# A change to a kernel

A Trainium2 kernel in Tile. Each change is traced through the code before it is run; then its result is given, and at the end why.

## The inputs

From the reference program:

~~~python
D_MODEL = 1024
BATCH = 1
SEQ = 1024
DEPTH = 2
GRID_W = 64
CTX_LEN = 256
MIX_WIDTH = D_MODEL
N_MIXERS = 4
GROUP_WIDTH = MIX_WIDTH // N_MIXERS
HEAD_DIM = 64
RWKV_HEADS = GROUP_WIDTH // HEAD_DIM
DECAY_LORA = 64
ICLR_LORA = 64
GATE_LORA = 128
READ_COLS = GATE_LORA + GROUP_WIDTH
STATE_COLS = 2 * GROUP_WIDTH + 2 * DECAY_LORA + 2 * ICLR_LORA
RWKV_COLS = READ_COLS + STATE_COLS
POOL_WINDOWS = (2, 4, 8, 16)
POOL_GROUP_DIM = GROUP_WIDTH // len(POOL_WINDOWS)
FOURIER_GROUPS = 4
FOURIER_GROUP_DIM = GROUP_WIDTH // FOURIER_GROUPS
CONV_WIDTH = 31
N_IN = RWKV_COLS + GROUP_WIDTH + GROUP_WIDTH + 2 * GROUP_WIDTH
D_FF = -(-8 * D_MODEL // (3 * 256)) * 256
RMS_EPS = 1e-6
GN_EPS = 64e-5
LN_EPS = 1e-5
POS_BASE = 10000.0
kernel_name = 'hybrid_rwkv7_pool_fnet_conformer_dit'
~~~

The reference program's inputs, by name, type and shape:

~~~text
x: float32 [1, 1024, 1024]
c: float32 [1, 1024]
ctx: float32 [1, 256, 1024]
c_ctx: float32 [1024]
w_mod: float32 [2, 1024, 6144]
b_mod: float32 [2, 6144]
norm1_g: float32 [2, 1024]
norm2_g: float32 [2, 1024]
w_in: float32 [2, 1024, 2176]
w_out: float32 [2, 1024, 1024]
rwkv_mu_prev: float32 [2, 1152]
rwkv_mu_next: float32 [2, 1152]
rwkv_w0: float32 [2, 2, 256]
rwkv_w2: float32 [2, 2, 64, 256]
rwkv_a0: float32 [2, 2, 256]
rwkv_a2: float32 [2, 2, 64, 256]
rwkv_g2: float32 [2, 128, 256]
rwkv_k_k: float32 [2, 256]
rwkv_k_a: float32 [2, 256]
rwkv_r_k: float32 [2, 4, 64]
rwkv_gn_w: float32 [2, 256]
rwkv_gn_b: float32 [2, 256]
pool_w: float32 [2, 4, 64, 64]
pool_scale: float32 [2, 256]
fourier_w: float32 [2, 256, 256]
conv_dw_w: float32 [2, 31, 256]
conv_dw_b: float32 [2, 256]
conv_ln_g: float32 [2, 256]
conv_ln_b: float32 [2, 256]
conv_pw: float32 [2, 256, 256]
ffn_w_in: float32 [2, 1024, 5632]
ffn_w_out: float32 [2, 2816, 1024]
final_norm_g: float32 [1024]
~~~

## The kernel

This version passes the check below. Parts that the changes do not touch are left out, as marked.

~~~python
import math
from contextlib import contextmanager
import numpy as np
import concourse.bass as bass
from concourse import mybir
F32 = mybir.dt.float32
F32R = mybir.dt.float32r
AF = mybir.ActivationFunctionType
ALU = mybir.AluOpType
PSUM = bass.MemoryType.PSUM
DRAM = bass.MemoryType.DRAM
L = 2
D = 1024
T = 1024
TC = 256
NK = 8
NIN = 17
G = 256
NFF = 22
GRID_W = 64
TBS = [("x", 0, 512), ("x", 512, 512), ("c", 0, 256)]
EC = math.exp(-0.5)
PASS = 1e-3 / 2.4
GAPS = 16
MLAG = 5
CLAG = (4, 1, 2)
SIDE = 4000
SOLVE = 4
TAPS = 5
FILL = ((3.3, 1.0, 1.2), (2.6, 0.6, 1.2))
POOL_W = (2, 4, 8, 16)
CB_GL, CB_R, CB_K, CB_V, CB_W, CB_A, CB_POOL, CB_FOUR, CB_CA, CB_CB = 0, 1, 3, 5, 7, 8, 9, 11, 13, 15
PV = [("n1g", 8), ("n2g", 8), ("bmod", 48), ("mup", 9), ("mun", 9), ("w0", 4), ("a0", 4), ("kk", 2), ("ka", 2),
# ... lines 34 to 38 left out
PV_N = _o
CV = [("ident", 128), ("id64", 64), ("ones", 128), ("blk", 128), ("hs", 512), ("mask", 128), ("c64", 128), ("s64", 128), ("pinv", 2),
# ... lines 41 to 45 left out
CV_N = _o
def tile_hybrid_dit(tc, I, out, dbg=None, nlayers=L):
    nc = tc.nc
    from contextlib import ExitStack
    es = ExitStack()
    with es:
        cpool = es.enter_context(tc.tile_pool(name="cpool", bufs=1))
        big = es.enter_context(tc.tile_pool(name="big", bufs=1))
        pps = es.enter_context(tc.tile_pool(name="pps", bufs=1, space=PSUM))
        dr = es.enter_context(tc.tile_pool(name="dr", bufs=1, space=DRAM))
        K = _Kernel(tc, nc, cpool, big, pps, dr, I, out, dbg)
        K.run(nlayers)
class _Kernel:
    NB = {"t2": 73, "f2": 8, "c2": 10, "cp": 2, "m2": 4, "ps": 2, "pb": 2, "pc": 2, "pf": 2}
    NG = 6
    def __init__(s, tc, nc, cpool, big, pps, dr, I, out, dbg):
        s.tc, s.nc, s.cpool, s.big, s.pps, s.dr, s.I, s.out, s.dbg = tc, nc, cpool, big, pps, dr, I, out, dbg
        s.n = s.ngp = s.ndense = 0
    def nm(s, base):
        s.n += 1
        return f"{base}{s.n}"
    def t2(s, dt=F32, tag="t2"):
        return s.big.tile([128, 512], dt, tag=tag, name=s.nm(tag + "_"), bufs=s.NB[tag])
    def f2(s, dt=F32):
        return s.t2(dt, "f2")
    def g(s):
        return s.big.tile([128, 128], F32, tag="g", name=s.nm("g_"), bufs=s.NG)
    def ps(s, tag="ps"):
        return s.pps.tile([128, 512], F32, tag=tag, name=s.nm(tag + "_"), bufs=s.NB[tag])
    def gps(s):
        s.ngp += 1
        return s.ps(("ps", "pc", "pb")[s.ngp % 3])
    def rows(s, nrow, segs, tag="t2"):
        res = [[None, None, None] for _ in range(nrow)]
        for r in res:
            if "x" in segs:
                r[0], r[1] = s.t2(tag=tag), s.t2(tag=tag)
        if "c" in segs:
            for a in range(0, nrow, 2):
                t = s.t2(tag=tag)
                for b in range(min(2, nrow - a)):
                    res[a + b][2] = t[:, b * 256:(b + 1) * 256]
        return res
    def act_row(s, segs):
        r = [None, None, None]
        for i, (seg, o, n) in enumerate(TBS):
            if seg not in segs:
                continue
            if seg == "x":
                r[i] = (s.t2(F32R), s.t2(F32R))
            else:
                t = s.t2(F32R)
                r[i] = (t[:, 0:256], t[:, 256:512])
        return r
    def mm(s, o, l, r, start, stop):
        s.nc.tensor.matmul(o, l, r, start=start, stop=stop)
    @contextmanager
    def low(s, by=40000):
        s.tc.cur_priority += by
        yield
        s.tc.cur_priority -= by
    def dump(s, name, ap, off=0):
        if s.dbg and name in s.dbg:
            w = ap.shape[-1]
            s.nc.sync.dma_start(s.dbg[name][:, off:off + w], ap)
    def lab(s, x):
        s.label = x
        if s.dbg is not None:
            s.dbg.setdefault("_labs", []).append((s.nc.cur_bb.bb.instructions[-1].name, x))
    def consts(s):
        nc = s.nc
        s.fg = s.cpool.tile([128, 8], F32, name="fg")
        s.cc = s.cpool.tile([128, 8, 2], F32, name="cc")
        nc.sync.dma_start(s.cc, s.I["cc"])
        s.sc = s.cpool.tile([128, 8, 2], F32, name="sc")
        nc.scalar.activation(s.sc, s.cc, AF.Silu)
        s.pv = [s.cpool.tile([128, PV_N], F32, name=f"pv{l}") for l in range(L)]
        cv = s.cpool.tile([128, CV_N], F32, name="cv")
        s.C = {n: cv[:, CV_OFF[n]:CV_OFF[n] + w] for n, w in CV}
# ... lines 125 to 128 left out
        s.mod = [s.cpool.tile([128, 2, 48], F32, name=f"mod{l}") for l in range(L)]
        s.dv = []
        for l in range(L):
            d = s.cpool.tile([128, 85], F32, name=f"dv{l}")
            t = s.cpool.tile([128, 9], F32, name=f"dvt{l}")
# ... lines 134 to 136 left out
            nc.vector.tensor_scalar(d[:, 11:13], s.P(l, "kk"), -0.5, None, ALU.mult)
            for j, (n, w) in enumerate((("w0", 4), ("a0", 4), ("ka", 2))):
                nc.vector.tensor_scalar(d[:, 13 + 4 * j:13 + 4 * j + w], s.P(l, n), 0.5, None, ALU.mult)
            nc.vector.tensor_scalar(d[:, 23:85], s.P(l, "dww"), 0.5, None, ALU.mult)
            s.dv.append(d)
        s.A = [s.cpool.tile([128, 2, 2, 8], F32, name=f"A{l}") for l in range(L)]
    def P(s, l, n, j=None):
        o = PV_OFF[n]
        w = dict(PV)[n]
        return s.pv[l][:, o:o + w] if j is None else s.pv[l][:, o + j:o + j + 1]
    def mod_half(s, l, j, half):
        nc = s.nc
        s.lab("mod")
        ps = s.ps("pf")
        for k in range(8):
            w = s.t2(tag="m2")
            nc.sync.dma_start(w, s.I["wmod"][l, 2 * j + half, k // 2][:, (k % 2) * 512:(k % 2 + 1) * 512])
            s.mm(ps[0:2, :], s.sc[:, k, :], w, k == 0, k == 7)
            yield 2048 * PASS
        row = s.t2(tag="m2")
        nc.scalar.copy(row[0:2, :], ps[0:2, :])
        yield 0
        pt = s.ps("pf")
        for b in range(4):
            s.mm(pt[:, 2 * b:2 * b + 2], row[0:2, b * 128:(b + 1) * 128], s.C["ident"][0:2, 0:2], True, True)
        o = j * 8 + half * 4
        nc.vector.tensor_tensor(
            s.mod[l][:, :, o:o + 4],
            pt[:, 0:8].rearrange("p (b t) -> p t b", t=2),
            s.P(l, "bmod")[:, o:o + 4].unsqueeze(1).broadcast_to([128, 2, 4]), ALU.add)
        if j in (1, 4) and half == 1:
            ni = 0 if j == 1 else 1
            g = s.P(l, "n1g" if ni == 0 else "n2g")
            for t in range(2):
                nc.vector.scalar_tensor_tensor(s.A[l][:, t, ni, :], s.mod[l][:, t, j * 8:j * 8 + 8], 1.0, g, ALU.add, ALU.mult)
        yield 2048 * PASS
    def wsplit(s, raw):
        hi, lo = [s.f2(F32R)[:, :raw.shape[-1]] for _ in range(2)]
        s.split(raw, hi, lo)
        return hi, lo
    def wload(s, src, lo=0, hi=1024):
        r = []
        for o in range(lo, hi, 512):
            w = min(512, hi - o)
            raw = s.t2(tag="m2")[:, :w]
            s.nc.sync.dma_start(raw, src[:, o:o + w])
            hl = s.wsplit(raw)
            r += [tuple(x[:, i * 128:(i + 1) * 128] for x in hl) for i in range(w // 128)]
        return r
    def wload2(s, src, cb, f0):
        raw = s.t2(tag="m2")
        s.nc.sync.dma_start(raw.rearrange("p (c n) -> p c n", c=2),
                            src[cb:cb + 2, :, f0 * 128:f0 * 128 + 256].rearrange("c p n -> p c n"))
        hl = s.wsplit(raw)
        return [[tuple(x[:, (2 * c + i) * 128:(2 * c + i + 1) * 128] for x in hl) for i in range(2)] for c in range(2)]
    def gemm(s, ps, w, acts, n):
        last = len(acts) - 1
        for i, ((wh, wl), (ah, al)) in enumerate(zip(w, acts)):
            s.mm(ps[:, :n], wh, ah, i == 0, False)
            s.mm(ps[:, :n], wh, al, False, False)
            s.mm(ps[:, :n], wl, ah, False, i == last)
    def split(s, src, hi, lo):
        nc = s.nc
        nc.scalar.copy(hi, src)
        nc.vector.tensor_tensor(lo, src, hi.bitcast(F32), ALU.subtract)
    def rstd_g(s, parts, n, nch, epscol, heads, ptag, tiles):
        nc = s.nc
        w = n // 4
        lhs = s.C["blk"][:, 48:80] if heads else s.C["ones"][:, 0:32]
        if len(parts) > 2:
            ps = s.ps(ptag)
        for j, a in enumerate(parts):
            sq = tiles(j)
            nc.scalar.activation(sq[:, :n], a, AF.Square)
            if len(parts) > 2:
                for g in range(4):
                    s.mm(ps[32 * g:32 * g + 32, :w], lhs, sq[:, g * w:(g + 1) * w], j == 0, j == len(parts) - 1)
            elif j:
                nc.vector.tensor_tensor(acc[:, :n], acc[:, :n], sq[:, :n], ALU.add)
            else:
                acc = sq
        yield
        if len(parts) <= 2:
            ps = s.ps(ptag)
            for g in range(4):
                s.mm(ps[32 * g:32 * g + 32, :w], lhs, acc[:, g * w:(g + 1) * w], True, True)
        r = tiles(len(parts))
        nc.scalar.activation(r[:, :w], ps[:, :w], AF.Sqrt, bias=s.C["eps"][:, epscol:epscol + 1], scale=1.0 / nch)
        nc.vector.reciprocal(r[:, :w], r[:, :w])
        yield
        yield
        ps = s.ps(ptag)
        for g in range(4):
            s.mm(ps[:, g * w:(g + 1) * w], s.C["hs"][:, g * 128:(g + 1) * 128], r[:, :w], True, True)
        return ps[:, :n]
    def rstd(s, *a):
        g = s.rstd_g(*a)
        while True:
            try:
                next(g)
            except StopIteration as e:
                return e.value
    def norm_tb(s, l, ni, h, tb, act):
        nc = s.nc
        seg, _, n = TBS[tb]
        t = 0 if seg == "x" else 1
        shj = 0 if ni == 0 else 3
        r = s.rstd([h[k][tb] for k in range(NK)], n, D, 0, False, "ps", lambda j: s.t2())
        for k in range(NK):
            hi, lo = act[k][tb]
            sh = s.mod[l][:, t, shj * 8 + k:shj * 8 + k + 1]
            xn = s.t2()
            nc.vector.scalar_tensor_tensor(xn[:, :n], h[k][tb], s.A[l][:, t, ni, k:k + 1], r, ALU.mult, ALU.mult)
            nc.scalar.activation(hi, xn[:, :n], AF.Identity, bias=sh)
            nc.vector.scalar_tensor_tensor(lo, xn[:, :n], sh, hi.bitcast(F32), ALU.add, ALU.subtract)
    def shift(s, l, cb, u, o):
        nc = s.nc
        mp, mn, c0 = s.P(l, "mup", cb), s.P(l, "mun", cb), s.dv[l][:, cb:cb + 1]
        for tb, (seg, _, n) in enumerate(TBS):
            if u[tb] is None:
                continue
            nc.scalar.activation(o[tb], u[tb], AF.Identity, scale=c0)
            nc.vector.scalar_tensor_tensor(o[tb][:, 1:n], u[tb][:, 0:n - 1], mp, o[tb][:, 1:n], ALU.mult, ALU.add)
            nc.vector.scalar_tensor_tensor(o[tb][:, 0:n - 1], u[tb][:, 1:n], mn, o[tb][:, 0:n - 1], ALU.mult, ALU.add)
        if u[0] is not None:
            nc.vector.scalar_tensor_tensor(o[1][:, 0:1], u[0][:, 511:512], mp, o[1][:, 0:1], ALU.mult, ALU.add)
            nc.vector.scalar_tensor_tensor(o[0][:, 511:512], u[1][:, 0:1], mn, o[0][:, 511:512], ALU.mult, ALU.add)
    def dense(s, l, cb, acts, segs, tag="pf"):
        w = s.wload(s.I["win"][l, cb])
        s.u = u = s.rows(1, segs)[0]
        for tb, (seg, _, n) in enumerate(TBS):
            if u[tb] is None:
                continue
            ps = s.ps(tag)
            for i in range(NK):
                ah, al = acts[i][tb]
                wh, wl = w[i]
                s.mm(ps[:, :n], wh, ah, i == 0, False)
                s.mm(ps[:, :n], wh, al, False, False)
                s.mm(ps[:, :n], wl, ah, False, i == NK - 1)
                if i % 2:
                    if i == NK - 1:
                        s.nc.scalar.copy(u[tb], ps[:, :n])
                    yield n * 6 * PASS
    def spill(s, rows, dst):
        for tb, (_, o, n) in enumerate(TBS):
            if rows[tb] is not None:
                s.nc.sync.dma_start(dst[:, 512 * tb:512 * tb + n], rows[tb])
    def rest(s, l, R, acts, segs):
        nc = s.nc
        R.hc, R.pu, R.eo = [], [], {}
        for b in range(2):
            s.lab("conv1")
            yield from s.dense(l, CB_CA + b, acts, segs)
            ua = s.u
            yield from s.dense(l, CB_CB + b, acts, segs)
            for tb in range(3):
                if ua[tb] is not None:
                    nc.scalar.activation(s.u[tb], s.u[tb], AF.Tanh, scale=0.5)
                    nc.vector.scalar_tensor_tensor(ua[tb], s.u[tb], 1.0, ua[tb], ALU.add, ALU.mult)
            d = s.dr.tile([128, 1280], F32, name=s.nm("hc"))
            s.spill(ua, d)
            R.hc.append(d)
        for b in range(2):
            s.lab("pool1")
            yield from s.dense(l, CB_POOL + b, acts, segs)
            d = s.dr.tile([128, 1280], F32, name=s.nm("pu"))
            s.spill(s.u, d)
            R.pu.append(d)
        R.rest1 = True
        for b in range(2):
            s.lab("four1")
            yield from s.dense(l, CB_FOUR + b, acts, segs)
            s.four1(R, b, s.u, segs)
    BLOCKS = [("x", 0, 352), ("x", 352, 352), ("x", 704, 320), ("c", 0, 256)]
    def window(s, src, seg, o, m, halo, tag):
        n, base = (1024, 0) if seg == "x" else (256, 1024)
        w = s.t2(tag=tag)
        lo, hi = max(o - halo, 0), min(o + m + halo, n)
        a, b = lo - o + halo, hi - o + halo
        if a:
            s.nc.gpsimd.memset(w[:, 0:a], 0.0)
        if b < m + 2 * halo:
            s.nc.gpsimd.memset(w[:, b:m + 2 * halo], 0.0)
        s.nc.sync.dma_start(w[:, a:b], src[:, base + lo:base + hi])
        return w
    def conv2(s, l, R, segs, swB, ymix):
        nc = s.nc
        while not R.rest1:
            yield
        for seg, o, m in s.BLOCKS:
            if seg not in segs:
                continue
            a2 = []
            for b in range(2):
                s.lab("conv2")
                w = s.window(R.hc[b], seg, o, m, 15, "c2")
                a, g = s.t2(tag="c2")[:, :m], s.t2(tag="c2")[:, :m]
                tap = lambda j: s.dv[l][:, 23 + b * 31 + j:24 + b * 31 + j]
                nc.vector.tensor_scalar(a, w[:, 15:15 + m], tap(15), s.P(l, "dwb", b), ALU.mult, ALU.add)
                nc.scalar.activation(g, w[:, 14:14 + m], AF.Copy, scale=tap(14))
                yield
                rest = [j for j in range(31) if j not in (14, 15)]
                for q, j in enumerate(rest):
                    if q % 5 in (1, 3):
                        t_ = s.t2(tag="cp")[:, :m]
                        nc.scalar.activation(t_, w[:, j:j + m], AF.Copy, scale=tap(j))
                        nc.gpsimd.tensor_tensor(g, g, t_, ALU.add)
                    else:
                        nc.vector.scalar_tensor_tensor(a, w[:, j:j + m], tap(j), a, ALU.mult, ALU.add)
                    if q % TAPS == TAPS - 1:
                        yield
                nc.vector.tensor_tensor(a, a, g, ALU.add)
                a2.append(a)
            s.weave.start(s.conv3(l, seg, o, m, a2, swB, ymix), tail=True)
    def conv3(s, l, seg, o, m, a2, swB, ymix):
        nc = s.nc
        for _ in range(CLAG[0]):
            yield
        s.lab("conv3")
        ps = s.ps()
# ... lines 358 to 362 left out
        for _ in range(CLAG[1]):
# ... lines 364 to 369 left out
        for _ in range(CLAG[2]):
# ... lines 371 to 378 left out
    def ystore(s, k, o, y, ymix):
        s.nc.sync.dma_start(ymix[k][:, o:o + y.shape[-1]], y)
        s.dump(f"y{k}", y, o)
    def pool(s, l, R, segs, swA, ymix):
        nc = s.nc
        for b in range(2):
            for seg, o, m_ in s.BLOCKS:
                if seg not in segs:
                    continue
                s.lab("pool")
                n = 1024 if seg == "x" else 256
                W = m_ + 16
                up = s.window(R.pu[b], seg, o, m_, 8, "c2")
                a = up[:, 8:8 + m_]
                yield
                cur, tot = up, s.t2(tag="c2")
                tmp = [s.t2(tag="c2"), s.t2(tag="c2")]
                for g in range(2 * b + 2):
                    w = POOL_W[g]
                    hw = w // 2
                    p0 = 0 if g < 2 * b + 1 else 64
                    nxt = tmp[g % 2]
                    m = W - w + 1
                    nc.vector.tensor_tensor(nxt[p0:, 0:m], cur[p0:, 0:m], cur[p0:, hw:hw + m], ALU.add)
                    if g >= 2 * b:
                        q = 64 * (g - 2 * b)
                        st = 8 - hw
                        nc.vector.tensor_tensor(tot[q:q + 64, :m_], nxt[q:q + 64, st:st + m_], nxt[q:q + 64, st + 1:st + 1 + m_], ALU.add)
                    cur = nxt
                yield
                d = tmp[0]
                nc.vector.scalar_tensor_tensor(d[:, :m_], tot[:, :m_], s.C["pinv"][:, b:b + 1], a, ALU.mult, ALU.subtract)
                for e, t in ((0, 0), (1, n - 8)):
                    if not o <= t < o + m_:
                        continue
                    t -= o
                    ct = s.C["pedge"][:, (b * 2 + e) * 8:(b * 2 + e) * 8 + 8]
                    nc.vector.tensor_tensor(d[:, t:t + 8], tot[:, t:t + 8], ct, ALU.mult)
                    nc.vector.tensor_tensor(d[:, t:t + 8], d[:, t:t + 8], a[:, t:t + 8], ALU.subtract)
                yield
                yield
                ps = s.ps()
                s.mm(ps[:, :m_], swA[1][:, 256 + b * 128:256 + (b + 1) * 128], d[:, :m_], True, True)
                nc.scalar.activation(tot[:, :m_], ps[:, :m_], AF.Identity, scale=s.P(l, "psc", b))
                s.ystore(2 + b, (0 if seg == "x" else 1024) + o, tot[:, :m_], ymix)
    def four1(s, R, b, u, segs):
        nc = s.nc
        for seg in segs:
            H = 512 if seg == "x" else 128
# ... lines 428 to 433 left out
            R.eo[seg, b] = e = s.dr.tile([128, 2 * H], F32, name=s.nm("eo"))
            nc.sync.dma_start(e[:, 0:H], ev)
            nc.sync.dma_start(e[:, H:2 * H], od)
    def four2(s, R, segs, swB, ymix):
# ... lines 438 to 442 left out
            ps = s.ps("pf")
# ... lines 444 to 447 left out
        for seg in segs:
            s.lab("four2")
            n = 1024 if seg == "x" else 256
            H = n // 2
# ... lines 452 to 458 left out
            ps = s.ps("pf")
# ... lines 460 to 467 left out
            for ti in range(nt):
                ps = s.ps("pf")
# ... lines 470 to 476 left out
                yield 1.7
            altr = s.t2(tag="m2")
            nc.sync.dma_start(altr[0:1, 0:H], s.I["alt" + seg])
            ac = 0 if seg == "x" else 1
            altcol = s.C["altcol"][:, ac:ac + 1]
            ps = s.ps("pf")
            for b in range(2):
                for ti in range(nt):
                    s.mm(ps[:, b:b + 1], z[ti][:, b * 128:(b + 1) * 128], altcol, ti == 0, False)
                s.mm(ps[:, b:b + 1], zm[0:1, b * 128:(b + 1) * 128], altcol[0:1, :], False, True)
                yield 0.2 * nt + 0.2
            pm = zm[:, 256:258]
            nc.scalar.copy(pm, ps[:, 0:2])
            cs = []
            for part in range(2):
                pb = [s.ps("pf"), s.ps("pf")]
                for ti in range(nt):
                    tab = s.t2(tag="m2")
                    nc.sync.dma_start(tab[:, :H], s.I["dft" + seg][ti][:, part * H:(part + 1) * H])
                    for b in range(2):
                        s.mm(pb[b][:, :H], z[ti][:, part * 256 + b * 128:part * 256 + (b + 1) * 128], tab[:, 0:H],
                             ti == 0, part == 1 and ti == nt - 1)
                        yield H * 4 * PASS
                for b in range(2):
                    if part == 0:
                        s.mm(pb[b][:, :H], zm[0:1, b * 128:(b + 1) * 128], altr[0:1, 0:H], False, True)
                        c_ = t_()
                        nc.scalar.copy(c_[:, :H], pb[b][:, :H])
                        cs.append(c_)
                        yield H * 4 * PASS
                        continue
                    if seg == "x":
                        y0, y1 = t_(), t_()
# ... lines 510 to 520 left out
    def rwkv1(s, l, acts, segs_r, swA, ymix):
        nc = s.nc
        both = ("x", "c")
        R = _Rwkv()
        R.l, R.segs_r, R.swA, R.ymix = l, segs_r, swA, ymix
        R.store, R.rings, R.rest1 = {}, {}, False
        R.rest2 = R.sided = False
        R.rows = {n: s.dr.tile([128, 2, 1280], F32, name=s.nm("rw")) for n in ("wa", "k", "kn", "r", "v")}
        R.gl = s.dr.tile([128, 1280], F32, name=s.nm("rw"))
        def pr(cb, segs):
            for _ in s.dense(l, cb, acts, segs, "ps" if s.ndense % 2 else "pc"):
                if late and next(late[0], 0) == 0:
                    late.pop(0)
            s.ndense += 1
            o = s.rows(1, segs)[0]
            s.shift(l, cb, s.u, o)
            return o
        def knorm(b, k):
            for tb, (seg, _, n) in enumerate(TBS):
                s.lab("knorm")
                sq, r = s.t2(), s.t2()
                nc.scalar.activation(sq[:, :n], k[tb], AF.Square, scale=s.P(l, "kk", b))
                w = n // 4
                yield
# ... lines 545 to 551 left out
                yield
                yield
                yield
                ps = s.ps("pb")
                for g in range(4):
                    s.mm(ps[:, g * w:(g + 1) * w], s.C["hs"][:, g * 128:(g + 1) * 128], r[:, :w], True, True)
                nc.vector.scalar_tensor_tensor(sq[:, :n], k[tb], s.dv[l][:, 11 + b:12 + b], ps[:, :n], ALU.mult, ALU.mult)
                nc.sync.dma_start(R.rows["kn"][:, b, 512 * tb:512 * tb + n], sq[:, :n])
        late = []
        for b, cb in enumerate((CB_W, CB_A)):
            o = pr(cb, both)
            if b == 0:
                for a in o:
                    nc.scalar.activation(a, a, AF.Tanh)
            s.spill(o, R.rows["wa"][:, b, :])
        for b in range(2):
            k = pr(CB_K + b, both)
            s.spill(k, R.rows["k"][:, b, :])
            late.append(knorm(b, k))
        for b in range(2):
            s.spill(pr(CB_V + b, both), R.rows["v"][:, b, :])
        for b in range(2):
            s.spill(pr(CB_R + b, segs_r), R.rows["r"][:, b, :])
        o = pr(CB_GL, segs_r)
        for a in o:
            if a is not None:
                nc.scalar.activation(a, a, AF.Tanh, scale=0.5)
                nc.gpsimd.tensor_scalar(a, a, 0.5, 0.5, ALU.mult, ALU.add)
        s.spill(o, R.gl)
        assert not late
        R.smask = s.t2()
        nc.gpsimd.memset(R.smask, 1.0)
        nc.gpsimd.memset(R.smask.rearrange("p (c t) -> p c t", t=64)[:, :, 0:1], 0.0)
        return R
    def rwkv2(s, R, fill, side):
        hss = [("c", i) for i in range(2)] + [("x", i) for i in range(8)]
        N = len(hss)
        F = [s.stage(R, *h) for h in hss]
        W = s.weave = _Weave(s, fill)
        W.start(side, SIDE)
        for it in range(-3, N):
            while it == -1 and not R.rest2:
                W.fill(1.0)
            ch = iter(())
# ... lines 596 to 599 left out
            for g in range(GAPS):
                if g == 0:
                    if 0 <= it + 1 < N:
                        if it == -1:
                            s.states(R, F[0])
                            for h in range(2):
                                s.nc.gpsimd.memset(F[0].VS[h][64 * h:64 * h + 64, :], 0.0)
                        tb_ = W.start(s.front_b(R, F[it + 1]))
                    if 0 <= it + 2 < N:
                        tx = W.start(s.inner(R, F[it + 2]))
                    if it + 3 < N:
                        s.loads(R, F[it + 3])
                    if it >= 1 and F[it - 1].rd:
                        W.start(s.finish(R, F[it - 1]))
                if g == GAPS // 2:
                    if 0 <= it + 2 < N:
                        F[it + 2].v = s.slices(R, "v", F[it + 2], "v")
                    if it + 3 < N:
                        tp = W.start(s.prep(R, F[it + 3]))
                W.next(ch, None)
                W.step()
                W.fill(FILL[R.l][min(max(it + 2, 0), 2)])
            for _ in ch:
                pass
            for t in (tb_ if 0 <= it + 1 < N else None, tx if 0 <= it + 2 < N else None, tp if it + 3 < N else None):
                W.drain(t)
# ... lines 626 to 631 left out
    def rg(s, R, name, depth, tag="t2"):
        ring = R.rings.setdefault(name, [[], 0])
        if len(ring[0]) < depth:
            ring[0].append(s.t2(tag=tag))
        ring[1] += 1
        return ring[0][(ring[1] - 1) % depth]
    def stage(s, R, seg, i):
        F = _Rwkv()
        F.seg, F.i, F.ne = seg, i, (2 if seg == "c" else 8)
        F.e = [i, F.ne - 1 - i]
        F.off = 1024 if seg == "c" else 0
        F.rd = seg in R.segs_r
        return F
    def slices(s, R, name, F, ring):
        v = s.rg(R, ring, 1).rearrange("q (b d t) -> q b d t", b=2, d=2)
        for d in range(2):
            o = F.off + 128 * F.e[d]
            s.nc.sync.dma_start(v[:, :, d, :], R.rows[name][:, :, o:o + 128])
        return v
    def loads(s, R, F):
        F.wa, F.k, F.kn = [s.slices(R, n, F, n) for n in ("wa", "k", "kn")]
        if F.rd:
            F.r = s.slices(R, "r", F, "r")
    @staticmethod
    def nat(v, b, d, rev=True):
        return v[:, b, d, ::-1] if d and rev else v[:, b, d, :]
    def prep(s, R, F):
# ... lines 659 to 684 left out
        nc.scalar.activation(Pt, iP, AF.Exp, scale=-0.5 * EC)
        nc.scalar.activation(iP, iP, AF.Exp, scale=0.5 * EC)
        F.PC = s.big.tile([128, 8], F32, tag="pcs", name=s.nm("pcs"), bufs=5)
# ... lines 688 to 713 left out
        if rd:
# ... lines 715 to 717 left out
            R.store["k", F.seg, F.i] = s.dr.tile([128, 512], F32, name=s.nm("ks"))
# ... lines 719 to 723 left out
    def inner(s, R, F):
        nc = s.nc
        BK = F.BK
        N = 128 if F.rd else 64
        F.W = [[s.rg(R, f"W{h}{d}", 3) for d in range(2)] for h in range(2)]
        Ad = s.dr.tile([2, 2, 4, 2, 32, 32], F32, name=s.nm("Ad"))
        for d in range(2):
            for h in range(2):
# ... lines 732 to 736 left out
                W = F.W[h][d].rearrange("q (u n) -> q u n", n=128)
# ... lines 738 to 774 left out
        Td = s.dr.tile([2, 8, 2, 32, 32], F32, name=s.nm("Td"))
# ... lines 776 to 783 left out
    def states(s, R, F):
        F.VS, F.UV = [[s.rg(R, f"{n}{h}", 2) for h in range(2)] for n in ("VS", "UV")]
# ... lines 786 to 792 left out
        ps = s.ps("pb")
# ... lines 794 to 808 left out
        for _ in range(MLAG):
# ... lines 810 to 822 left out
        ps = s.ps("pb")
# ... lines 824 to 839 left out
        ps = s.ps("pb")
# ... lines 841 to 847 left out
    def chain(s, R, F, nxt):
        nc = s.nc
        own = [slice(0, 64), slice(64, 128)]
        PH = [(p, h) for p in range(2) for h in range(2)]
# ... lines 852 to 855 left out
        for c in range(2):
            wu = lambda p: (c * 2 + p) * 128
            G_ = [None, None]
# ... lines 859 to 897 left out
    def finish(s, R, F):
        nc = s.nc
        l = R.l
        lab = lambda: s.lab(f"rread.{F.seg}{F.i}")
        lab()
        key = F.seg, F.ne - 1 - F.i
        if F.i < F.ne // 2:
            R.store["y", F.seg, F.i] = s.dr.tile([128, 512], F32, name=s.nm("yb"))
            nc.sync.dma_start(R.store["y", F.seg, F.i], F.y)
            return
        y, ks = F.y, s.rg(R, "ksum", 1)
        w = [s.rg(R, "tmp", 4) for _ in range(2)]
# ... lines 910 to 926 left out
        ps = s.ps("pb")
# ... lines 928 to 933 left out
        lab()
        ps = yield from s.rstd_g([y], 512, 64, 2, True, "pb", lambda j: w[j])
        lab()
        nc.vector.tensor_tensor(y, y, ps, ALU.mult)
        for p in range(2):
            nc.scalar.activation(dp(y)[:, :, p, :], dp(y)[:, :, p, :], AF.Identity, scale=s.P(l, "gnw", p), bias=s.P(l, "gnb", p))
        ps = s.ps("pb")
        s.mm(ps, s.C["blk"], ks, True, True)
# ... lines 942 to 947 left out
        ps = s.ps("pb")
# ... lines 949 to 956 left out
            for p in range(2):
                nc.sync.dma_start(R.ymix[p][:, to:to + 128], dp(y)[:, d, p, :])
                s.dump(f"y{p}", dp(y)[:, d, p, :], to)
    def run(s, nlayers):
        nc = s.nc
        s.consts()
        h = s.rows(NK, ("x", "c"))
        pos = s.t2()
        nc.sync.dma_start(pos[:, 0:320], s.I["pos"])
        for tb, (seg, o, n) in enumerate(TBS):
            for k in range(NK):
                nc.sync.dma_start(h[k][tb], s.I["xT"][:, k, 512 * tb:512 * tb + n])
                if seg == "c":
                    continue
                hv = h[k][tb].rearrange("p (r c) -> p r c", c=GRID_W)
                if k < 4:
                    r0 = k * 16 + o // 64
                    pe = pos[:, r0:r0 + 8].unsqueeze(2).broadcast_to([128, 8, 64])
                else:
                    pe = pos[:, k * 64 - 192:k * 64 - 128].unsqueeze(1).broadcast_to([128, 8, 64])
                nc.vector.tensor_tensor(hv, hv, pe, ALU.add)
        for j in range(2):
            for half in range(2):
                for _ in s.mod_half(0, j, half):
                    pass
        acts = [s.act_row(("x", "c")) for _ in range(NK)]
        s.lab("norm1")
        for tb in range(3):
            s.norm_tb(0, 0, h, tb, acts)
        for l in range(nlayers):
            last = l == L - 1
            segs = ("x",) if last else ("x", "c")
            tbs = [tb for tb in range(3) if TBS[tb][0] in segs]
            swA, swB = [s.t2(), s.t2()], [s.t2(), s.t2()]
            for i in range(2):
                nc.sync.dma_start(swA[i], s.I["swA"][l][:, i * 512:(i + 1) * 512])
                nc.sync.dma_start(swB[i], s.I["swB"][l][:, i * 512:(i + 1) * 512])
            hd = [s.dr.tile([128, 1280], F32, name=s.nm("hd")) for _ in range(NK)]
            for tb in tbs:
                for k in range(NK):
                    n = TBS[tb][2]
                    nc.sync.dma_start(hd[k][:, 512 * tb:512 * tb + n], h[k][tb])
            ymix = [s.dr.tile([128, 1280], F32, name=s.nm("ymix")) for k in range(NK)]
            ho = [s.dr.tile([128, 1280], F32, name=s.nm("ho")) for k in range(NK)]
            with s.tc.manual_schedule(engines={mybir.EngineType.PE}):
                s.lab("rwkvproj")
                R = s.rwkv1(l, acts, segs, swA, ymix)
                def fill():
                    yield from s.rest(l, R, acts, segs)
                    R.rest2 = True
                    for j in range(2, 6):
                        for half in range(2):
                            yield from s.mod_half(l, j, half)
                    yield from s.four2(R, segs, swB, ymix)
                    late = [] if last else [(j, half) for j in range(2) for half in range(2)]
                    while not R.sided:
                        if not late:
                            yield None
                        else:
                            yield from s.mod_half(l + 1, *late.pop(0))
                    for tb in tbs[::-1]:
                        yield from s.outp(l, tb, hd, ho, ymix)
                    for a in late:
                        yield from s.mod_half(l + 1, *a)
                def side():
                    yield from s.conv2(l, R, segs, swB, ymix)
                    yield from s.pool(l, R, segs, swA, ymix)
                    while len(s.weave.tails):
                        yield
                    R.sided = True
                s.rwkv2(R, fill(), side())
            h = s.rows(NK, segs)
            acts = [[None] * 3 for _ in range(NK)]
            for tb in tbs[::-1]:
                for k in range(NK):
                    nc.sync.dma_start(h[k][tb], ho[k][:, 512 * tb:512 * tb + TBS[tb][2]])
            ws = []
            for cb in range(0, NK, 2):
                ws += s.wload2(s.I["wout"][l], cb, 0)
            for tb in tbs[::-1]:
                seg, _, n = TBS[tb]
                if seg == "x":
                    s.lab("outproj")
                    ya = []
                    for k in range(2):
                        y = s.t2()
                        nc.sync.dma_start(y, ymix[k][:, 512 * tb:512 * tb + n])
                        ya.append((s.t2(F32R), s.t2(F32R)))
                        s.split(y, *ya[k])
                    for cb in range(NK):
                        s.resid(l, 2, cb, tb, ws[cb], ya, h)
                s.lab("norm2")
                for k in range(NK):
                    acts[k][tb] = s.act_row((seg,))[tb] if seg == "c" else (s.t2(F32R), s.t2(F32R))
                s.norm_tb(l, 1, h, tb, acts)
            s.lab("ffn")
            for f0 in range(0, NFF, 2):
                hid = []
                for f in range(f0, f0 + 2):
                    wg = s.wload(s.I["ffin"][l, f])
                    sg = [None] * 3
                    for tb in tbs:
                        n = TBS[tb][2]
                        ps = s.gps()
                        s.gemm(ps, wg, [a[tb] for a in acts], n)
                        sg[tb] = s.t2()
                        nc.scalar.activation(sg[tb][:, :n], ps[:, :n], AF.Silu)
                    wu = s.wload(s.I["ffin"][l, NFF + f])
                    hr = s.act_row(segs)
                    for tb in tbs:
                        n = TBS[tb][2]
                        ps = s.gps()
                        s.gemm(ps, wu, [a[tb] for a in acts], n)
                        nc.vector.tensor_tensor(sg[tb][:, :n], ps[:, :n], sg[tb][:, :n], ALU.mult)
                        s.split(sg[tb][:, :n], *hr[tb])
                    hid.append(hr)
                if f0 + 2 < NFF:
                    for cb in range(0, NK, 2):
                        w = s.wload2(s.I["ffout"][l], cb, f0)
                        for c in range(2):
                            for tb in tbs:
                                s.resid(l, 5, cb + c, tb, w[c], [a[tb] for a in hid], h)
                else:
                    ws = []
                    for cb in range(0, NK, 2):
                        ws += s.wload2(s.I["ffout"][l], cb, f0)
                    order = [2, 0, 1] if not last else tbs
                    for tb in order:
                        s.lab("ffn")
                        for cb in range(NK):
                            s.resid(l, 5, cb, tb, ws[cb], [a[tb] for a in hid], h)
                        if not last:
                            if tb == order[0]:
                                acts = [[None] * 3 for _ in range(NK)]
                            s.lab("norm1")
                            for k in range(NK):
                                acts[k][tb] = s.act_row((TBS[tb][0],))[tb] if TBS[tb][0] == "c" else (s.t2(F32R), s.t2(F32R))
                            s.norm_tb(l + 1, 0, h, tb, acts)
                        else:
                            s.lab("final")
                            s.final(h, tb)
    def outp(s, l, tb, hi_, ho, ymix):
        nc = s.nc
        seg, _, n = TBS[tb]
        t, ks = (0, range(2, NK)) if seg == "x" else (1, range(NK))
        s.lab("outp")
        acts = []
        for k in ks:
            y = s.t2()[:, :n]
            nc.sync.dma_start(y, ymix[k][:, 512 * tb:512 * tb + n])
            if seg == "c":
                a = s.t2(F32R, "c2")
                a = a[:, 0:256], a[:, 256:512]
            else:
                a = s.t2(F32R, "c2"), s.t2(F32R, "c2" if k < 6 else "cp")
            s.split(y, *a)
            acts.append(a)
            yield 0.1
        for cb in range(NK):
            s.lab("outp")
            w = s.wload(s.I["wout"][l, cb], ks[0] * 128)
            r = s.t2()[:, :n]
            nc.sync.dma_start(r, hi_[cb][:, 512 * tb:512 * tb + n])
            ps = s.ps("pf")
            for i, ((wh, wl), (ah, al)) in enumerate(zip(w, acts)):
                s.mm(ps[:, :n], wh, ah, i == 0, False)
                s.mm(ps[:, :n], wh, al, False, False)
                s.mm(ps[:, :n], wl, ah, False, i == len(acts) - 1)
                if i == len(acts) - 1:
                    nc.vector.scalar_tensor_tensor(r, ps[:, :n], s.mod[l][:, t, 16 + cb:17 + cb], r, ALU.mult, ALU.add)
                    nc.sync.dma_start(ho[cb][:, 512 * tb:512 * tb + n], r)
                if i % 2:
                    yield n * 6 * PASS
    def final(s, h, tb):
        nc = s.nc
        r = s.rstd([h[k][tb] for k in range(NK)], 512, D, 0, False, "ps", lambda j: s.t2())
        for k in range(NK):
            y = s.t2()
            nc.vector.scalar_tensor_tensor(y, h[k][tb], s.fg[:, k:k + 1], r, ALU.mult, ALU.mult)
            nc.sync.dma_start(s.out[:, k, 512 * tb:512 * tb + 512], y)
    def resid(s, l, gj, cb, tb, w, acts, h):
        seg, _, n = TBS[tb]
        t = 0 if seg == "x" else 1
        ps = s.gps()
        s.gemm(ps, w, acts, n)
        s.nc.vector.scalar_tensor_tensor(h[cb][tb], ps[:, :n], s.mod[l][:, t, gj * 8 + cb:gj * 8 + cb + 1],
                                         h[cb][tb], ALU.mult, ALU.add)
class _Rwkv:
    pass
class _Weave:
    def __init__(s, k, fill):
        s.k, s.live, s.labs, s.prio, s.tails, s.filler, s.owed = k, [], {}, {}, [], fill, 0.0
    def next(s, g, end):
        s.k.lab(s.labs.get(g, s.k.label))
        with s.k.low(s.prio.get(g, 0)):
            r = next(g, end)
        s.labs[g] = s.k.label
        if r is end and g in s.tails:
            s.tails.remove(g)
        return r
    def start(s, g, prio=0, tail=False):
        s.live.append(g)
        if tail:
            s.tails.append(g)
        s.prio[g] = prio
        return g
    def step(s):
        for g in list(s.live):
            if s.next(g, s) is s:
                s.live.remove(g)
    def drain(s, g):
        while g in s.live:
            if s.next(g, s) is s:
                s.live.remove(g)
    def fill(s, cost):
        s.owed += cost
        while s.filler is not None and s.owed > 0:
            c = s.next(s.filler, s)
            if c is s:
                s.filler = None
            elif c is None:
                s.owed = 0.0
                break
            else:
                s.owed -= c
def _chan(a):
    a = np.asarray(a)
    c = a.shape[-1]
    return np.moveaxis(a.reshape(a.shape[:-1] + (c // 128, 128)), -1, 0)
def _const_arrays():
    cv = np.zeros((128, CV_N), np.float32)
    def put(n, a):
        cv[:, CV_OFF[n]:CV_OFF[n] + a.shape[1]] = a
# ... lines 1190 to 1213 left out
    def enc(p):
        a = np.arange(p, dtype=np.float32)[:, None] * om[None, :].astype(np.float32)
        return np.concatenate([np.sin(a), np.cos(a)], axis=-1).astype(np.float32)
    er, ec = enc(T // GRID_W), enc(GRID_W)
    pos = np.concatenate([er.T.reshape(4, 128, 16).transpose(1, 0, 2).reshape(128, 64),
                          ec.T.reshape(4, 128, 64).transpose(1, 0, 2).reshape(128, 256)], axis=1)
# ... lines 1220 to 1238 left out
    for seg, n in (("x", T), ("c", TC)):
        H = n // 2
# ... lines 1241 to 1254 left out
def _pack(i):
    i = {k: np.asarray(v) for k, v in i.items()}
    A = _const_arrays()
    xT = np.concatenate([i["x"][0].T.reshape(8, 128, T), i["ctx"][0].T.reshape(8, 128, TC)], axis=2)
    A["xT"] = xT.transpose(1, 0, 2)
    A["cc"] = np.stack([_chan(i["c"][0]), _chan(i["c_ctx"])], axis=-1)
    def wt(w):
        l, k, c = w.shape
        return w.reshape(l, k // 128, 128, c // 128, 128).transpose(0, 3, 2, 1, 4).reshape(l, c // 128, 128, k)
# ... lines 1264 to 1269 left out
    G_ = lambda n: np.moveaxis(_chan(i[n]), 1, 0)
# ... lines 1271 to 1288 left out
def kernel(**inputs):
# ... lines 1290 to 1293 left out
    arrays, I = {}, {}
    for name, a in _pack(inputs).items():
        arrays[f"in_{name}"] = a
        I[name] = nc.dram_tensor(f"in_{name}", a.shape, mybir.dt.from_np(a.dtype), kind="ExternalInput").ap()
    out = nc.dram_tensor("out_0", (128, NK, T), F32, kind="ExternalOutput").ap()
# ... lines 1299 to 1304 left out
~~~

## The check

Each version is built for the chip and then run in the instruction-level simulator with its race detector on. The run must end, and the outputs must be finite and agree with the reference within bounds. A version can fail by a data race, a semaphore race, a deadlock, NaN or inf, wrong values, a read of memory that it has not written, or a refusal by the build. The simulator fills memory that was never written with NaN and refuses most reads of bytes that still belong to an earlier tile. Tile gives a tile its slot at its first write; tiles of one tag take their slots in the order in which the code first writes them, while other ready work may be reordered; a deadlock over slots is found when the kernel is built. The race detector takes semaphore waits and drains, with what follows from them, as order. Queue order serves between TensorE's matmuls and transposes, except in the row-tile case below; on another engine it does not order a compute instruction's write after an earlier compute instruction's read, whatever the distance. It also counts as data races, when nothing orders them, two engines on one PSUM bank and 32-partition quadrant, reads included; two matmuls from different row tiles of one tiling mode into one bank and quadrant; and two Pool instructions in which different Q7 cores both read or both write the same 16 partitions, the cores being counted from each operand's start partition. A wait on an engine's compute instruction covers its earlier compute instructions. Most reads of SBUF or PSUM bytes last written under another tensor's name are refused, padding included.

## Change 1, to the kernel above

~~~diff
--- before.py
+++ after.py
@@ -144,32 +144,66 @@
         o = PV_OFF[n]
         w = dict(PV)[n]
         return s.pv[l][:, o:o + w] if j is None else s.pv[l][:, o + j:o + j + 1]
-    def mod_half(s, l, j, half):
+    def mod_tile(s, l, j, half, k, tag):
+        w = s.t2(tag=tag)
+        s.nc.sync.dma_start(w, s.I["wmod"][l, 2 * j + half, k // 2][:, (k % 2) * 512:(k % 2 + 1) * 512])
+        return w
+    def mod_done(s, l, j, half, pt, nt):
+        nc = s.nc
+        o = j * 8 + half * 4
+        nc.vector.tensor_tensor(
+            s.mod[l][:, 0:nt, o:o + 4],
+            pt[:, 0:4 * nt].rearrange("p (b t) -> p t b", t=nt),
+            s.P(l, "bmod")[:, o:o + 4].unsqueeze(1).broadcast_to([128, nt, 4]), ALU.add)
+        if j in (1, 4):
+            ni = 0 if j == 1 else 1
+            g = s.P(l, "n1g" if ni == 0 else "n2g")
+            for t in range(nt):
+                nc.vector.scalar_tensor_tensor(s.A[l][:, t, ni, half * 4:half * 4 + 4], s.mod[l][:, t, o:o + 4], 1.0,
+                                               g[:, half * 4:half * 4 + 4], ALU.add, ALU.mult)
+    def mod_pe(s, l, j, half, tag="m2"):
         nc = s.nc
         s.lab("mod")
         ps = s.ps("pf")
         for k in range(8):
-            w = s.t2(tag="m2")
-            nc.sync.dma_start(w, s.I["wmod"][l, 2 * j + half, k // 2][:, (k % 2) * 512:(k % 2 + 1) * 512])
-            s.mm(ps[0:2, :], s.sc[:, k, :], w, k == 0, k == 7)
+            s.mm(ps[0:2, :], s.sc[:, k, :], s.mod_tile(l, j, half, k, tag), k == 0, k == 7)
             yield 2048 * PASS
-        row = s.t2(tag="m2")
+        row = s.t2(tag=tag)
         nc.scalar.copy(row[0:2, :], ps[0:2, :])
         yield 0
         pt = s.ps("pf")
         for b in range(4):
             s.mm(pt[:, 2 * b:2 * b + 2], row[0:2, b * 128:(b + 1) * 128], s.C["ident"][0:2, 0:2], True, True)
-        o = j * 8 + half * 4
-        nc.vector.tensor_tensor(
-            s.mod[l][:, :, o:o + 4],
-            pt[:, 0:8].rearrange("p (b t) -> p t b", t=2),
-            s.P(l, "bmod")[:, o:o + 4].unsqueeze(1).broadcast_to([128, 2, 4]), ALU.add)
-        if j in (1, 4) and half == 1:
-            ni = 0 if j == 1 else 1
-            g = s.P(l, "n1g" if ni == 0 else "n2g")
-            for t in range(2):
-                nc.vector.scalar_tensor_tensor(s.A[l][:, t, ni, :], s.mod[l][:, t, j * 8:j * 8 + 8], 1.0, g, ALU.add, ALU.mult)
+        s.mod_done(l, j, half, pt, 2)
         yield 2048 * PASS
+    def mod_sum(s, l, j, half, dve, lag=0):
+        nc = s.nc
+        nt = 1 if l == L - 1 and j > 1 else 2
+        acc = [s.t2() for _ in range(nt)]
+        for k in range(8):
+            s.lab("mod")
+            w = s.mod_tile(l, j, half, k, "t2")
+            for t in range(nt):
+                sc = s.sc[:, k, t:t + 1]
+                if dve and k:
+                    nc.vector.scalar_tensor_tensor(acc[t], w, sc, acc[t], ALU.mult, ALU.add)
+                elif dve:
+                    nc.vector.tensor_scalar(acc[t], w, sc, None, ALU.mult)
+                elif k:
+                    x = s.t2()
+                    nc.scalar.activation(x, w, AF.Copy, scale=sc)
+                    nc.gpsimd.tensor_tensor(acc[t], acc[t], x, ALU.add)
+                else:
+                    nc.scalar.activation(acc[t], w, AF.Copy, scale=sc)
+            yield
+        for _ in range(lag):
+            yield
+        s.lab("mod")
+        pt = s.ps("pf")
+        for b in range(4):
+            for t in range(nt):
+                s.mm(pt[:, nt * b + t:nt * b + t + 1], acc[t][:, b * 128:(b + 1) * 128], s.C["ones"][:, 0:1], True, True)
+        s.mod_done(l, j, half, pt, nt)
     def wsplit(s, raw):
         hi, lo = [s.f2(F32R)[:, :raw.shape[-1]] for _ in range(2)]
         s.split(raw, hi, lo)
@@ -531,6 +565,9 @@
             for _ in s.dense(l, cb, acts, segs, "ps" if s.ndense % 2 else "pc"):
                 if late and next(late[0], 0) == 0:
                     late.pop(0)
+                for g in mods[:2]:
+                    if next(g, 0) == 0:
+                        mods.remove(g)
             s.ndense += 1
             o = s.rows(1, segs)[0]
             s.shift(l, cb, s.u, o)
@@ -558,6 +595,7 @@
                 nc.vector.scalar_tensor_tensor(sq[:, :n], k[tb], s.dv[l][:, 11 + b:12 + b], ps[:, :n], ALU.mult, ALU.mult)
                 nc.sync.dma_start(R.rows["kn"][:, b, 512 * tb:512 * tb + n], sq[:, :n])
         late = []
+        mods = [] if l else [s.mod_sum(l, j, half, half, 4) for j in range(2, 6) for half in range(2)]
         for b, cb in enumerate((CB_W, CB_A)):
             o = pr(cb, both)
             if b == 0:
@@ -578,7 +616,7 @@
                 nc.scalar.activation(a, a, AF.Tanh, scale=0.5)
                 nc.gpsimd.tensor_scalar(a, a, 0.5, 0.5, ALU.mult, ALU.add)
         s.spill(o, R.gl)
-        assert not late
+        assert not late and not mods, len(mods)
         R.smask = s.t2()
         nc.gpsimd.memset(R.smask, 1.0)
         nc.gpsimd.memset(R.smask.rearrange("p (c t) -> p c t", t=64)[:, :, 0:1], 0.0)
@@ -963,22 +1001,29 @@
         h = s.rows(NK, ("x", "c"))
         pos = s.t2()
         nc.sync.dma_start(pos[:, 0:320], s.I["pos"])
-        for tb, (seg, o, n) in enumerate(TBS):
+        def load(tb, k):
+            seg, o, n = TBS[tb]
+            nc.sync.dma_start(h[k][tb], s.I["xT"][:, k, 512 * tb:512 * tb + n])
+            if seg == "c":
+                return
+            hv = h[k][tb].rearrange("p (r c) -> p r c", c=GRID_W)
+            if k < 4:
+                r0 = k * 16 + o // 64
+                pe = pos[:, r0:r0 + 8].unsqueeze(2).broadcast_to([128, 8, 64])
+            else:
+                pe = pos[:, k * 64 - 192:k * 64 - 128].unsqueeze(1).broadcast_to([128, 8, 64])
+            nc.vector.tensor_tensor(hv, hv, pe, ALU.add)
+        mods = [s.mod_pe(0, 1, 0, "t2"), s.mod_sum(0, 1, 1, True), s.mod_pe(0, 0, 0, "t2"), s.mod_sum(0, 0, 1, False)]
+        for k in range(NK):
+            for g in mods:
+                next(g)
+            load(0, k)
+        for tb in (1, 2):
             for k in range(NK):
-                nc.sync.dma_start(h[k][tb], s.I["xT"][:, k, 512 * tb:512 * tb + n])
-                if seg == "c":
-                    continue
-                hv = h[k][tb].rearrange("p (r c) -> p r c", c=GRID_W)
-                if k < 4:
-                    r0 = k * 16 + o // 64
-                    pe = pos[:, r0:r0 + 8].unsqueeze(2).broadcast_to([128, 8, 64])
-                else:
-                    pe = pos[:, k * 64 - 192:k * 64 - 128].unsqueeze(1).broadcast_to([128, 8, 64])
-                nc.vector.tensor_tensor(hv, hv, pe, ALU.add)
-        for j in range(2):
-            for half in range(2):
-                for _ in s.mod_half(0, j, half):
-                    pass
+                load(tb, k)
+        for g in mods:
+            for _ in g:
+                pass
         acts = [s.act_row(("x", "c")) for _ in range(NK)]
         s.lab("norm1")
         for tb in range(3):
@@ -1004,20 +1049,11 @@
                 def fill():
                     yield from s.rest(l, R, acts, segs)
                     R.rest2 = True
-                    for j in range(2, 6):
-                        for half in range(2):
-                            yield from s.mod_half(l, j, half)
                     yield from s.four2(R, segs, swB, ymix)
-                    late = [] if last else [(j, half) for j in range(2) for half in range(2)]
                     while not R.sided:
-                        if not late:
-                            yield None
-                        else:
-                            yield from s.mod_half(l + 1, *late.pop(0))
+                        yield None
                     for tb in tbs[::-1]:
                         yield from s.outp(l, tb, hd, ho, ymix)
-                    for a in late:
-                        yield from s.mod_half(l + 1, *a)
                 def side():
                     yield from s.conv2(l, R, segs, swB, ymix)
                     yield from s.pool(l, R, segs, swA, ymix)
@@ -1050,7 +1086,14 @@
                     acts[k][tb] = s.act_row((seg,))[tb] if seg == "c" else (s.t2(F32R), s.t2(F32R))
                 s.norm_tb(l, 1, h, tb, acts)
             s.lab("ffn")
+            mods = [] if last else [s.mod_sum(l + 1, j, half, True) for j in range(6) for half in range(2)]
             for f0 in range(0, NFF, 2):
+                with s.low():
+                    for g in mods[:2 if f0 == 2 else 1 if f0 else 0]:
+                        for _ in g:
+                            pass
+                        mods.remove(g)
+                s.lab("ffn")
                 hid = []
                 for f in range(f0, f0 + 2):
                     wg = s.wload(s.I["ffin"][l, f])
~~~

### Trace

1. Hunks in order.
- `mod_half` is split into `mod_tile`, `mod_done`, `mod_pe` (two-row matmul, tag parameter, `pf` bank) and `mod_sum` (accumulation on VectorE, or ScalarE with Pool, into `acc` of tag `t2`, then ones-matmuls into a `pf` bank).
- `rwkv1`: `pr` advances `mods[:2]` at each dense yield. For l = 0 there are 8 generators, j 2..5. The assertion now covers `mods`.
- `run` start: four generators are woven with the loads of `h`, then drained.
- `fill`: all `mod_half` calls are removed, for both l and l+1.
- FFN: `mods` for layer l+1, j 0..5 with two halves, drained by a slice at each `f0`.

2. Is the arithmetic of `mod_sum` right? `w` is [128, 512], and `s.sc[:, k, t:t+1]` is a [128, 1] fp32 scalar. After k = 0..7, `acc[t]` holds per-partition partial sums. The matmul takes `acc[t][:, b*128:(b+1)*128]` as the stationary operand and ones [128, 1] as the moving one, so the output [128, 1] sums over partitions. It lands in column `nt*b+t`, and `mod_done` reads "p (b t) -> p t b" with t=nt. The indices agree. Each output column is one complete matmul with start True; as the Trainium skill's PSUM page says, start clears written bits and not data, so the earlier columns of the bank survive.

3. Are the operands legal? Pool does `tensor_tensor(acc[t], acc[t], x, ALU.add)`, all three in SBUF. The ScalarE Copy with a [128, 1] scale writes SBUF. VectorE in `mod_done` has one PSUM input, `pt`, while `bmod` is in SBUF. `A` and `mod` are SBUF. All accesses start at partition 0. Nothing is refused here.

4. `A` by halves: for j = 1, half 1, `o` = 12, so `mod[:, t, 12:16]` goes to `A[:, t, 0, 4:8]` with `g[:, 4:8]`. For j = 4, half 0, `o` = 32 goes to `A[:, t, 1, 0:4]`. This matches the old full-width form. With nt = 1 (layer 1, j > 1) only t = 0 is written. In layer 1 after the mixer, `tbs` holds only x blocks, so `t` is 0 in `outp`, `resid` and the second norm. The t = 1 columns are not needed there.

5. Start of `run`: do the `pf` banks (2) suffice? In each of 8 rounds, generators 0 and 2 each do one matmul into their own `ps`, while 1 and 3 only accumulate. Two banks are held. In the drain, generator 0 copies `row`, which frees its bank, then takes `pt`; generator 1 takes a bank after `pt` is read; generator 2 copies and takes a bank; generator 3 follows. Never more than two are live in code order. The `t2` count is `h` 20, `pos` 1, acc 4, and a few weights: well under 73. All of mod columns 0..15 of layer 0 are written before `norm_tb(0, 0, ...)`.

6. `rwkv1`, l = 0: does the assertion hold? Each `dense` yields four times per block, 12 over three blocks. The calls are W, A, two K, two V, two R and one GL: 9, so 108 yields if `segs_r` is both segments, which is what `segs` passes for l = 0. A `mod_sum` with lag 4 needs 8 + 4 yields and a 13th `next` to end. Pairs run together, so four pairs take 52. `mods[:2]` is a copy, so removal in the loop is safe. A bare `yield` gives None, which is not 0. Layer 0 columns 16..47 are complete before `outp` and the FFN. `dense` there uses `ps` and `pc`, so the pair has `pf` to itself. `t2` holds 40 for `acts`, 4 for swA/swB, and roughly 6 to 15 for rows and sums, below 73.

7. FFN of layer 0: space. `acts` 40 and `h` 20 make 60 of `t2`. The generators run at the head of an `f0` trip, where `hid` of the trip before has had its last read issued; two acc and a weight give 63. Within a trip, the peak is 60 + 5 + about 6. No shortage in code order. Old weights use `m2` and `f2`, untouched.

8. FFN of layer 0: are all generators drained? `mods` has `j in range(6) for half in range(2)`: 12 entries. The slice is `mods[:2 if f0 == 2 else 1 if f0 else 0]`. With NFF = 22, `range(0, NFF, 2)` gives 0, 2, ..., 20, eleven trips. f0 = 0 takes 0; f0 = 2 takes 2 (j0 both halves); f0 = 4 takes j1 half 0; f0 = 6 takes j1 half 1; f0 = 12 takes j3 half 0; f0 = 20 takes the eleventh, j5 half 0. The total is 2 + 9 = 11. One entry is left: j = 5, half = 1. No assertion checks this list, and it is rebuilt as `[]` in the last layer.

9. Does any other line write it? j = 5, half 1 has `o` = 44, that is `s.mod[1][:, 0, 44:48]`. In `fill`, the calls for l and for l+1 are both gone, and `rwkv1` gives `[] if l`. So nobody printed writes these four columns. `mod{l}` is a `cpool` tile allocated once under its own name, with no earlier tile in its bytes through that tag.

10. Who reads them? Layer 1's FFN calls `s.resid(l, 5, cb, tb, ...)`, whose scalar is `s.mod[l][:, t, gj * 8 + cb:...]`, column 40 + cb. For cb 4..7 that is 44..47, unwritten. Its fill is NaN, so `h[4..7]` turn NaN on the first such `resid` (f0 = 0). Then `final` sums squares over all eight chunks, so `r` is NaN and the whole output with it.

11. Earlier hazards? `norm_tb(1, 0, ...)` in the last FFN trip needs j0 and j1, written by f0 = 6. The dependency is on tiles that Tile tracks. Nothing earlier was found.

12. Weighing: the missing twelfth generator is certain on every schedule. The build has other writers for that tile and so is expected to go through; the bytes are never-written SBUF holding NaN, rather than bytes of an earlier tile, so the expected symptom is NaN arriving in `h` and the output. Reporting it as an unwritten read is the near alternative.

Verdict before the run: it produces NaN or inf (chance of passing: 3 in 100).

### Result

The version read memory that it had not written, or went out of bounds.

~~~text
RuntimeError: Attempt to read data for sbuf tensor mod1_79 (id: 13) accessed memory that's uninitialized
~~~

## Trying a fix

Steps 8 to 10 found this fault. The message's `mod1_79` is the tile `mod1`, whose columns 44:48 the undrained twelfth generator should write. The repair must supply a twelfth drain; trip 4 can take two sequentially, as trip 2 already does.

~~~diff
--- before.py
+++ after.py
@@ -1090,5 +1090,5 @@
             for f0 in range(0, NFF, 2):
                 with s.low():
-                    for g in mods[:2 if f0 == 2 else 1 if f0 else 0]:
+                    for g in mods[:2 if f0 in (2, 4) else 1 if f0 else 0]:
                         for _ in g:
                             pass
~~~

Trips 2 and 4 drain two each and the eight trips from 6 to 20 drain one each, which makes twelve. Columns 44:48 are then written before the second layer reads them. The generators of a trip run one after another, so the code-order peak of `t2` and `pf` stays that of trip 2. The remaining risk is a race or a value fault later in the second layer, which the first stop may have hidden. Chance of passing: 92 in 100.

The patched version passed the check.

The patched version passes, which confirms that the missing twelfth drain was the fault and that no second one hid behind it in this check; it was not run on a chip. The patch cures the fault: the missing sum is now computed. It gives up no part of the change, and only puts a second sum into the trip at `f0` = 4. Draining two in the last trip, `f0` = 20, would also have closed the count.

## Why change 1 failed

The deciding rule is that SBUF bytes never written may as a rule not be read by a VectorE instruction, its scalar operand included. It comes from the check's description and from the message; the missing writer is in the code. Before the change, `for j in range(2, 6)` in `fill` ran `mod_half` with both halves for both layers, so no count of trips could leave one out.

A chip would be harmed too (not run): the code never computes the last FFN gates of chunks 4 to 7.

The trace in hindsight. Step 8 decided it, with step 9 closing every other writer and step 10 naming the reader. The patched version's pass bears the cause out.

Step 12 is false in "the expected symptom is NaN arriving in `h` and the output": the read was refused, the alternative that step named. Step 10 is false in the same way where it has `h[4..7]` turn NaN and `r` and the output after it: the run stopped at the read.

The first result settles that the build goes through. Step 9 could speak only for the printed lines; the refused read, and the pass once the twelfth sum is drained, bear out that no left-out line writes those columns.

To carry over. Where a change spreads a list of generators over loop trips by a slice, add up the slices over the real trip count and compare the sum with the list length. If they differ, find which columns the leftover generator alone would write and who reads them.
